# A change to a kernel

A Trainium2 kernel in raw Bass. Each change is traced through the code before it is run; then its result is given, and at the end why.

## The inputs

From the reference program:

~~~python
D_MODEL = 2048
BATCH = 1
SEQ = 256
DEPTH = 1
D_MIX = D_MODEL
D_POOL = D_MIX // 2
POOL_WINDOWS = (2, 4, 8, 16)
N_POOL_GROUPS = len(POOL_WINDOWS)
POOL_GROUP_DIM = D_POOL // N_POOL_GROUPS
D_GLA = D_MIX - D_POOL
GLA_HEADS = 4
GLA_DV = D_GLA // GLA_HEADS
GLA_DK_TOTAL = D_GLA // 2
GLA_DK = GLA_DK_TOTAL // GLA_HEADS
GLA_GATE_RANK = 16
GATE_LOGIT_NORMALIZER = 16.0
CHUNK = 64
D_IN = D_POOL + 2 * GLA_DK_TOTAL + 2 * D_GLA + GLA_GATE_RANK
D_FF = 5632
EPS = 1e-6
DEPTH_2 = 2
HEAD_DIM = 128
N_HEADS_A = D_MODEL // HEAD_DIM
N_KV_A = 4
ROT_DIM = HEAD_DIM // 4
IDX_HEADS = 16
IDX_DIM = 64
IDX_ROT = IDX_DIM // 4
TOPK_MAX = 256
N_HEADS_B = D_MODEL // HEAD_DIM
N_KV_B = 4
BLOCK_Q = 128
PLE_DIM = 256
ROPE_THETA = 500000.0
LN_EPS = 1e-5
N_A_LAYERS = DEPTH_2 // 2
N_B_LAYERS = DEPTH_2 - N_A_LAYERS
ALPHA = (2.0 * DEPTH_2) ** 0.25
BETA = (8.0 * DEPTH_2) ** -0.25
WIDTH_A = N_HEADS_A * HEAD_DIM
KVW_A = N_KV_A * HEAD_DIM
WIDTH_B = N_HEADS_B * HEAD_DIM
def setup_inputs(seed=0):
    out = dict(first_inputs(seed))
    for name, value in second_inputs(seed + 1).items():
        if name != "x":
            out[name + "_2"] = value
    return out
def setup_inputs(seed=0):
    import zlib
    import numpy as np
    out = dict(_drawn_inputs(seed))
    spreads = {}
    factors = {'ffn1_norm': 6.188,
     'mix_norm': 3.862,
     'b_alpha': 8.0,
     'gla_norm': 8.0,
     'ffn2_norm': 8.0,
     'final_norm': 3.204}
    for name, (base, spread) in spreads.items():
        noise = np.random.default_rng([zlib.crc32(name.encode()), seed]).standard_normal(out[name].shape)
        drawn = base * np.exp(spread * noise) if base else spread * noise
        out[name] = __import__('jax').numpy.asarray(drawn.astype(out[name].dtype))
    for name, factor in factors.items():
        out[name] = (out[name] * factor).astype(out[name].dtype)
    return out
~~~

## The kernel

This version passes the check below. Parts that the changes do not touch are left out, as marked.

~~~python
from contextlib import ExitStack
import numpy as np
import concourse.bass as bass
from concourse import mybir
F32 = mybir.dt.float32
F32R = mybir.dt.float32r
I32 = mybir.dt.int32
ALU = mybir.AluOpType
ACT = mybir.ActivationFunctionType
AX = mybir.AxisListType
P = 128
SEQ = 256
TT = SEQ // P
D = 2048
KT = D // P
FF = 5632
NB = 512
HB = NB // 2
CH = 8
SPLIT = 4
EPS = 1e-6
LN_EPS = 1e-5
ALPHA = 4.0 ** 0.25
POOLS = (2, 4, 8, 16)
GH, GDK, GDV, CHUNK = 4, 128, 256, 64
KVH, HD = 4, 128
IH, ID = 16, 64
NSEL = 64
ROT, IROT = 16, 8
FAR = -3.0e38
TAKEN = -3.4e38
MAGIC = 1.5 * 2.0 ** 23
PI = 3.14159265
TWO_PI = (6.28125, 1.9350051879882812e-3, 3.0198e-7)
GAINS = 74
NORMED = ["ffn1_in0", "mix_pool", "ffn2_in0", "a_index"]
CONST = dict(ident=0, tri16=1, suf16=2, causal=3, strict=4, ntri=5, nones=6)
# ... lines 38 to 58 left out
    def __init__(self, name, kind, n, tiles, pair, weights, width=NB):
        self.name, self.kind, self.n, self.tiles = name, kind, n, tiles
        self.pair, self.weights, self.width = pair, weights, width
        self.r0 = self.a0 = 0
        self.before = {}
        self.ahead = []
        self.mid = {}
        self.late = False
        self.need = {}
    def chunk_tiles(self, c):
        if self.kind == "ple":
            return [c % 2]
        if self.tiles == KT:
            return [2 * c, 2 * c + 1]
        return [2 * c, 2 * c + 1] if c < 4 else [4 + c]
class Batch:
    def __init__(self, source, pair, kt, gain=None):
        self.source, self.pair, self.kt, self.gain = source, pair, kt, gain
        self.number = None
def paired_rounds(eng, stage, body):
    first = min(stage.n, 2) if stage.n > 4 else stage.n
    for k in range(first):
        body(k, k)
    if stage.n > first:
        with eng.Fori(0, (stage.n - first) // 2) as i:
            for u in range(2):
                body(i * 2 + (first + u), u)
def build(nc, A, out, upto=None):
    ctx = ExitStack()
    with ctx:
        def sb(name, shape, dt=F32):
            return ctx.enter_context(nc.sbuf_tensor(name, shape, dt))
        def overlaid(*groups):
            made = {}
            longest = max(groups, key=lambda g: sum(int(np.prod(s[1:])) for _, s, _ in g))
            for g in groups:
                if g is longest:
                    continue
                with ExitStack() as local:
                    for n, s, dt in g:
                        made[n] = local.enter_context(nc.sbuf_tensor(n, s, dt))
            for n, s, dt in longest:
                made[n] = sb(n, s, dt)
            return made
        sems = {}
        def sem(name):
            if name not in sems:
                sems[name] = ctx.enter_context(nc.semaphore(name))
            return sems[name]
# ... lines 108 to 124 left out
        bc = ab["bc"]
        sg = sb("sg", [P, 2, TT, HB])
        sgw = sg[:, :, :, :].rearrange("p a t n -> p a (t n)")
# ... lines 128 to 137 left out
        vrow = sb("vrow", [P, P])
        vec = sb("vec", [P, P])
        posi = sb("posi", [P, TT], I32)
        trig = sb("trig", [P, 6, TT, ROT + IROT])
        small = sb("small", [P, 96])
        bn = sb("bn", [P, TT, 4, 6])
        rsum = sb("rsum", [P, 8, 4])
        def const(name):
            return con[:, CONST[name] * P:(CONST[name] + 1) * P]
        ident = const("ident")
        parts = small[:, 0:8].rearrange("p (t n) -> p t n", t=TT)
        ssq, std, rstd = small[:, 8:10], small[:, 10:12], small[:, 12:14]
        eps_c, lneps_c, one_c = small[:, 14:15], small[:, 15:16], small[:, 16:17]
        mv = small[:, 18:22].rearrange("p (t n) -> p t n", t=TT)
# ... lines 152 to 154 left out
        bank = [ctx.enter_context(nc.psum_tensor(f"bank{b}", [P, NB], F32)) for b in range(8)]
        MB = [6, 7, 4, 5]
        def ffn(tag, w_in, w_out, xs, hs):
            w3 = w_in.rearrange("k (s f) -> k s f", s=2)
            got, f0 = [], 0
            for g, n in enumerate((8, 8, 6)):
                got.append(Stage(f"{tag}_in{g}", "ffn_in", n, KT, xs, (w3, 0, f0)))
                got.append(Stage(f"{tag}_out{g}", "ffn_out", 4, 2 * n, hs, (w_out, f0, 0)))
                f0 += n * HB
            return got
        W = A
        stages = ffn("ffn1", W["ffn1_w_in"], W["ffn1_w_out"], "P", "Q")
# ... lines 167 to 196 left out
        GAIN = dict(ffn1=0, mix=16, ffn2=32, final=48, pool=64, gla=72)
        def columns(buf, kt0=0):
            return lambda kt: [buf[:, t, (kt - kt0 + j) * P:(kt - kt0 + j + 1) * P] for j in range(2) for t in range(TT)]
        follows = {"ffn1_out2": ("P", "mix"), "mix_out": ("Q", "ffn2"), "ffn2_out2": ("Q", "final"), "gate0": ("P", None)}
        for n, s in enumerate(stages):
# ... lines 202 to 210 left out
            if s.kind == "head_gate" and nxt:
                for k, blocks in ((2, (0, 1)), (3, (2,)), (4, (3,))):
                    where = s.before if k < s.n else nxt.before
                    where.setdefault(k % s.n, []).extend(
                        Batch(columns(tm), nxt.pair, 4 * blk + 2 * j) for blk in blocks for j in range(2))
            if s.kind == "gate":
                made = [Batch(columns(h), s.pair, kt) for kt in range(0, KT, 2)]
                stages[n - 1].mid = {6: made[:2]}
                s.mid = {1: made[2:4], 3: made[4:6], 5: made[6:8]}
            if s.kind == "ffn_in" and nxt:
                s.hid_pair = nxt.pair
                nxt.before.setdefault(0, []).append(Batch(((s.n - 1) % 2,), nxt.pair, 2 * (s.n - 1)))
            if s.name in follows and nxt:
                pair, gain = follows[s.name]
                for k in range(s.n):
# ... lines 226 to 246 left out
        def batches_of(s, k, peeled):
            got = list(s.before.get(k, [])) if peeled else []
            if s.kind == "ffn_in" and not (peeled and k == 0):
                got.append(("hid", k))
            return got
        def resolve(s, b, u):
            if isinstance(b, Batch):
                return b.number, b.number % 2, b.pair, b.kt, b.gain
            k = b[1]
            return k - 1 + s.hid_batch0, (u - 1 + s.hid_batch0) % 2, s.hid_pair, (k - 1) * 2, None
        def acc(a, t):
            return bank[(a % 2) * 2 + t]
        def acc_par(s, u, t):
            return bank[((s.a0 + u) % 2) * 2 + t]
        uses, count = {}, {b: 0 for b in range(8)}
        def plan(name, m):
            b = MB[m]
            uses[name] = (b, count[b])
            count[b] += 1
# ... lines 266 to 302 left out
        def use(name):
            b, n = uses[name]
            assert emitted[b] == n, name
            emitted[b] += 1
            if n:
                nc.tensor.wait_ge(freed_s[b], n)
            if b in (4, 5) and issued[0]:
                nc.tensor.wait_ge(t_done, issued[0])
            return bank[b]
        def filled(ins, name):
            ins.then_inc(full[uses[name][0]], 1)
        def take(eng, name):
            b, n = uses[name]
            eng.wait_ge(full[b], n + 1)
            return bank[b]
        def release(ins, name):
            ins.then_inc(freed_s[uses[name][0]], 1)
        def wait_freed(eng, name):
            b, n = uses[name]
            eng.wait_ge(freed_s[b], n + 1)
        landed = [sem(f"weights_landed_{c}") for c in range(CH)]
        hi_done, lo_done, chunk_used = sem("weights_hi_done"), sem("weights_lo_done"), sem("chunk_used")
        acc_free = sem("acc_free")
        t_full, t_hi, t_done = sem("transposed"), sem("operand_hi_done"), sem("operand_done")
        silu_done = sem("silu_done")
        ident_in, const_in = sem("ident_in"), sem("const_in")
        LO0, USED0, FREE0 = CH, SPLIT, 2
        def round_before(s, k):
            if k:
                return s.name, k - 1
            q = stages[stages.index(s) - 1]
            return q.name, q.n - 1
        def sums_done(eng, s, k):
            eng.wait_ge(chunk_used, (s.r0 + k) * CH + (CH + USED0))
        def attention_done(eng, stage):
            for t in range(TT):
                wait_freed(eng, f"{'oa' if stage == 'a_out' else 'ob'}{t}_{KVH - 1}")
# ... lines 340 to 354 left out
        UQ, UK, UV = 1024, 1536, 2048
        def cols(t, first, n=P):
            return aq["u"][:, t, first:first + n]
        def narrow_back(pe, src, w, name):
            b = use(name)
            for t in range(TT):
                ins = pe.transpose(b[:, t * w:(t + 1) * w], src[0:w, t * P:(t + 1) * P], ident[0:w, 0:w])
            filled(ins, name)
        def narrow_normed(act, dst, w, name):
            b = take(act, name)
            for t in range(TT):
                ins = act.activation(dst[:, t, :], b[:, t * w:(t + 1) * w], ACT.Copy, scale=rstd[:, t:t + 1])
            release(ins, name)
# ... lines 368 to 370 left out
            def pool_sums(g):
                b = use(f"sum{g}")
                for j in range(2):
                    x = (2 * g + j) * P
                    pe.matmul(b[:, j * SEQ:(j + 1) * SEQ], u[:, 0, x:x + P], band[:, g, 0, :], start=True, stop=False)
                    ins = pe.matmul(b[:, j * SEQ + P:(j + 1) * SEQ], u[:, 1, x:x + P], band[:, g, 1, P:SEQ], start=False, stop=True)
                filled(ins, f"sum{g}")
            def pool_maps(g):
                wait_freed(pe, f"sum{g}")
                b = use(f"y{g}")
                for j in range(2):
                    for i in range(2):
                        ins = pe.matmul(b[:, j * SEQ:(j + 1) * SEQ], wpool[:, g, i, j * P:(j + 1) * P],
                                        pooled[:, g % 2, i, :], start=(i == 0), stop=(i == 1))
                filled(ins, f"y{g}")
            def chunk_states(n):
                t, half = n // 2, n % 2
                rows = slice(half * CHUNK, (half + 1) * CHUNK)
                pe.wait_ge(sem("ktail_done"), t + 1)
                for j in range(2):
                    b = use(f"kv{n}{j}")
                    for hd in (2 * j, 2 * j + 1):
                        ins = pe.matmul(b[:, (hd % 2) * GDV:(hd % 2 + 1) * GDV], u[rows, t, UK + hd * P:UK + (hd + 1) * P],
                                        u[rows, t, UV + hd * GDV:UV + (hd + 1) * GDV], start=True, stop=True)
                    filled(ins, f"kv{n}{j}")
# ... lines 396 to 501 left out
                act.copy(pair_hi["P"][:, kt:kt + 2, :], aq["pool_out"][:, kt:kt + 2, :]).then_inc(sem("pool_split_hi"), 1)
# ... lines 503 to 515 left out
        def gla_heads_out(dve, j):
            dve.wait_ge(acc_free, by_name["mix_gate"].a0 + j + 1 + FREE0)
            for t in range(TT):
                b = take(dve, f"og{t}{j}")
                for i in range(2):
                    hd = 2 * j + i
                    v_ = slice(hd * GDV, (hd + 1) * GDV)
                    ins = dve.scalar_tensor_tensor(tm[:, t, v_], b[:, i * GDV:(i + 1) * GDV], orstd[:, t * 4 + hd:t * 4 + hd + 1],
                                                   tm[:, t, 1024 + hd * GDV:1024 + (hd + 1) * GDV], ALU.mult, ALU.mult)
                release(ins, f"og{t}{j}")
# ... lines 526 to 574 left out
                dve.tensor_tensor(pair_lo["P"][:, kt:kt + 2, :], aq["pool_out"][:, kt:kt + 2, :],
                                  pair_hi["P"][:, kt:kt + 2, :].bitcast(F32), ALU.subtract).then_inc(sem("pool_split"), 1)
# ... lines 577 to 580 left out
        AK, AV, AI = 2048, 2560, 3072
        def group_of(first, gate, stage, k):
            if stage == first and k:
                return k - 1
            return KVH - 1 if stage == gate and k == 0 else None
        def index_use(n):
            return n // 8, n % 8 // 2 * 2, n % 2
        def index_step(stage, k, c):
            i = k * CH + c - 6 if stage == "a_kv" and c >= 0 else -1
            return range(2 * i, 2 * i + 2) if 0 <= i < 8 else ()
        def attention_a_pe(pe, stage, k, c):
# ... lines 592 to 611 left out
            for n in index_step(stage, k, c):
                t, pair0, half = index_use(n)
                S = P * (t + 1)
# ... lines 615 to 639 left out
            if c == 2:
                for t in range(TT):
                    wait_freed(pe, f"ka{t}")
                for t, name, i0, n in ((0, "l0", 0, 4), (1, "l10", 0, 2), (1, "l11", 2, 2)):
                    wait_freed(pe, f"qa{t}_{g}")
                    S = P * (t + 1)
# ... lines 646 to 667 left out
        def attention_a_act(act, stage, k, c):
# ... lines 669 to 679 left out
            for n in index_step(stage, k, c):
                S = P * (n // 8 + 1)
# ... lines 682 to 737 left out
        def attention_a_dve(dve, link, stage, k, c):
# ... lines 739 to 753 left out
            for n in index_step(stage, k, c):
                t, pair0, half = index_use(n)
                S = P * (t + 1)
# ... lines 757 to 770 left out
            if turns:
                t = turns[0]
                S = P * (t + 1)
# ... lines 774 to 817 left out
        PAIRS = ((0, 0), (1, 0), (1, 1))
        BK, BV = 2048, 2560
        def unit(i):
            places = [aq["unit_q"][:, n, :] for n in range(4)] + [ae["unit_e"][:, n, :] for n in range(5)]
            return places[3 * i:3 * i + 3]
        def last_group(stage, k):
            if stage == "b_gate" and k < 2:
                return KVH - 2 + k
            return k - 2 if stage == "b_q" and k >= 2 else None
# ... lines 827 to 919 left out
            def masked(dst, src, what):
                pool.tensor_tensor(dst.rearrange("p (a b) -> p a b", a=4), src.rearrange("p (a b) -> p a b", a=4),
                                   strict, ALU.mult).then_inc(sem(what), 1)
# ... lines 923 to 931 left out
        def beside_pe(pe, stage, k, c):
            if (stage, k, c) == ("ffn1_in0", 0, 7):
                pe.wait_ge(sem("vrow_in"), 80)
                filled(pe.transpose(use("gains")[:, 0:GAINS], vrow[0:GAINS, :], ident[0:GAINS, 0:GAINS]), "gains")
            gla_pe(pe, stage, k, c)
            attention_a_pe(pe, stage, k, c)
            attention_b_pe(pe, stage, k, c)
        def beside_act(act, stage, k, c):
            if (stage, k, c) == ("ffn1_in0", 0, 7):
                release(act.copy(vec[:, KT:GAINS], take(act, "gains")[:, KT:GAINS]), "gains")
                wait_freed(act, "gains")
            gla_act(act, stage, k, c)
            attention_a_act(act, stage, k, c)
            attention_b_act(act, stage, k, c)
        def beside_dve(dve, link, stage, k, c):
            if (stage, k, c) == ("ffn1_in0", 0, 7):
                wait_freed(dve, "gains")
                dve.memset(vrow[:, :], 1.0).then_inc(sem("ones_done"), 1)
            gla_dve(dve, link, stage, k, c)
            attention_a_dve(dve, link, stage, k, c)
            attention_b_dve(dve, link, stage, k, c)
        def gain_rows(eng, name, row, what):
            v = A[name] if len(A[name].shape) == 1 else A[name].rearrange("a n -> (a n)")
            v = v.rearrange("(r n) -> r n", n=P)
            eng.dma_start(vrow[row:row + v.shape[0], :], v).then_inc(sem(what), 16)
        block = ctx.enter_context(nc.Block())
        @block.sync
        def _(sp):
            xv = A["x"].rearrange("a (t p) n -> p (a t) n", p=P)
            for s in stages:
                w, k0, n0 = s.weights
                def load(k, u):
                    for c in range(CH):
                        tiles = s.chunk_tiles(c)
                        lo, n = k0 + tiles[0] * P, len(tiles) * P
                        if s is stages[0] and isinstance(k, int) and k == 0 and c % 2 == 0:
                            x_ = slice(c // 2 * NB, (c // 2 + 1) * NB)
                            sp.dma_start(h[:, :, x_], xv[:, :, x_]).then_inc(sem(f"x_in_{c // 2}"), 16)
                        sp.wait_ge(lo_done, (s.r0 + k) * CH + (c + 1))
                        col = n0 + (c // 2) * NB if s.kind == "ple" else n0 + k * NB
                        for i in range(2):
# ... lines 973 to 978 left out
                            else:
                                src = w[lo:lo + P, bass.ds(col + i * HB, HB)]
                                dst = raw[:, c, 0, i * HB:(i + 1) * HB]
                            sp.dma_start(dst, src).then_inc(landed[c], 16)
                paired_rounds(sp, s, load)
            view = out.rearrange("a (t p) n -> p (a t) n", p=P)
            for k in range(4):
                if last.kind == "gate":
                    sp.wait_ge(acc_free, FREE0 + last.a0 + k + 1)
                elif k == 0:
                    sp.wait_ge(acc_free, FREE0 + a)
                sp.dma_start(view[:, :, k * NB:(k + 1) * NB], h[:, :, k * NB:(k + 1) * NB]).then_inc(sem("stored"), 16)
            sp.wait_ge(sem("stored"), 64)
        @block.gpsimd
        def _(pool):
            for name, row in (("mix_norm", 16), ("ffn2_norm", 32), ("final_norm", 48), ("pool_scale", 64), ("gla_norm", 72)):
                gain_rows(pool, name, row, "vrow_in")
            pool.dma_start(con[:, P:], A["consts"][:, P:]).then_inc(const_in, 16)
            pool.dma_start(posi[:, :], A["positions_2"].rearrange("a (t p) -> p (a t)", p=P),
                           allow_slow_non_contiguous=True).then_inc(sem("pos_in"), 16)
            pool.dma_start(ab["walpha"][0:16, :], A["w_alpha"]).then_inc(sem("pool_in"), 16)
            pool.dma_start(ab["balpha"][0:1, :], A["b_alpha"]).then_inc(sem("pool_in"), 16)
            pool.dma_start(ae["band"][:, :, :, :], A["band"]).then_inc(sem("pool_in"), 16)
            pool.dma_start(ae["wpool"][:, :, :, :], A["w_pool"].rearrange("g (c p) d -> p g c d", p=P)).then_inc(sem("pool_in"), 16)
            if "a_index" in by_name:
                pool.wait_ge(chunk_used, by_name["mix_out"].r0 * CH + 1 + USED0)
                pool.dma_start(bc[:, 0, :], A["final_norm"].partition_broadcast(P)).then_inc(sem("final_in"), 16)
            if "a_kv" in by_name:
                mixer_a_pool(pool)
            for i, nm in enumerate(("a_out", "b_out")):
# ... lines 1009 to 1011 left out
                pool.dma_start(ae["ptm"][:, :, :], A["p_2"][i].rearrange("a (t p) n -> p (a t) n", p=P)).then_inc(sem("p_in"), 16)
                pool.dma_start(bc[:, 0, :], A["ln_g_2"][i].partition_broadcast(P)).then_inc(sem(f"ln_in_{i}"), 16)
                pool.dma_start(bc[:, 1, :], A["ln_b_2"][i].partition_broadcast(P)).then_inc(sem(f"ln_in_{i}"), 16)
                if i == 0 and "b_kv" in by_name:
                    mixer_b_pool(pool)
        @block.tensor
        def _(pe):
            pe.sem_inc(chunk_used, USED0)
            def transposes(s, b, u):
# ... lines 1021 to 1024 left out
                if not isinstance(b, Batch) or number >= 2:
                    pe.wait_ge(t_done, number - 1)
                if emitted[4 + parity]:
                    pe.wait_ge(freed_s[4 + parity], emitted[4 + parity])
# ... lines 1029 to 1039 left out
            def source_wait(s, b):
                if s.name == "mix_out":
                    for t in range(TT):
                        wait_freed(pe, f"og{t}{b.kt // 4 - 2}")
                elif b.kt % 4 == 0:
                    if s.kind in ("ple", "gate"):
                        pe.wait_ge(sem(f"normed_{s.name[-1]}"), b.kt // 4 + 1)
                    else:
                        pe.wait_ge(sem(f"x_in_{b.kt // 4}"), 16)
            def middle_wait(s, k):
                pe.wait_ge(acc_free, s.a0 + k + FREE0)
                if s.kind == "ln_out" and k == 1:
                    pe.wait_ge(sem("p_in"), 16 * (1 if s.name == "a_out" else 2))
# ... lines 1053 to 1073 left out
            def prev_of(s):
                return stages[stages.index(s) - 1]
# ... lines 1076 to 1078 left out
            for s in stages:
# ... lines 1080 to 1082 left out
                def round_(k, u):
                    peeled = isinstance(k, int)
                    if s.kind != "ple":
                        pe.wait_ge(acc_free, s.a0 + k + 1)
                    dst = [acc_par(s, u, t) for t in range(TT)]
                    tiles = [kt for c in range(CH) for kt in s.chunk_tiles(c)]
                    for c in range(CH):
                        for b in s.mid.get(c, []) if peeled and k == 0 else []:
                            source_wait(s, b)
                            transposes(s, b, u)
                        if c == 4:
                            todo = batches_of(s, k, peeled)
                            if peeled and s.before.get(k):
                                middle_wait(s, k)
                            for b in todo:
                                transposes(s, b, u)
                        if s.kind == "ple":
                            j = c // 2
                            dst = [acc(s.a0 + j, t) for t in range(TT)]
                            if c % 2 == 0:
                                pe.wait_ge(acc_free, s.a0 + j + 1)
                        if peeled and k == 0:
                            if s.name == "mix_out" and c < 4:
                                pe.wait_ge(sem("pool_split"), c + 1)
                            pe.wait_ge(t_done, s.need[c])
                        ins = multiply(s, k, u, c, dst, tiles[0], 1 if s.kind == "ple" else tiles[-1])
                        ins.then_inc(chunk_used, 1)
                        if peeled:
                            beside_pe(pe, s.name, k, c)
                paired_rounds(pe, s, round_)
        @block.scalar
        def _(act):
# ... lines 1115 to 1117 left out
            act.copy(one_c, eps_c)
            def split_hi(s, k, c, n):
                act.wait_ge(landed[c], (s.r0 + k) * 32 + 32)
                act.wait_ge(chunk_used, (s.r0 + k) * CH + (c + 1))
                w = s.width
                act.copy(whi[:, c % SPLIT, 0:n, 0:w], raw[:, c, 0:n, 0:w]).then_inc(hi_done, 1)
            def operand_hi(s, b, u):
                number, parity, pair, kt, gain = resolve(s, b, u)
                act.wait_ge(t_full, number + 1)
                src = bank[4 + parity]
                dst = pair_hi[pair]
                if gain is None:
                    act.copy(dst[:, bass.ds(kt, 2), :], src[:, :].rearrange("p (j n) -> p j n", j=2)).then_inc(t_hi, 1)
                else:
                    for j in range(2):
                        g = GAIN["gla"] + j if gain == "gla" else gain + kt + j
                        ins = act.activation(dst[:, kt + j, :], src[:, j * SEQ:(j + 1) * SEQ], ACT.Copy, scale=vec[:, g:g + 1])
                    ins.then_inc(t_hi, 1)
            squared = [0]
            def squares(blk):
                if squared[0]:
                    act.wait_ge(sem("squares_done"), squared[0])
                squared[0] += 1
                for t in range(TT):
                    ins = act.activation(sgw[:, t, :], h[:, t, blk * NB:(blk + 1) * NB], ACT.Square,
                                         accum_out=parts[:, t, blk:blk + 1])
                ins.then_inc(sem("squares_done"), 1)
            def root(n):
                act.wait_ge(sem("sumsq_done"), n + 1)
                act.activation(std, ssq, ACT.Sqrt, bias=eps_c, scale=1.0 / D).then_inc(sem("root_done"), 1)
                act.wait_ge(sem("rstd_done"), n + 1)
            def evacuate(s, k, u):
# ... lines 1150 to 1160 left out
                elif s.kind == "narrow":
                    sums_done(act, s, k)
                    w = s.width
                    act.copy((ab["rt"] if s.name == "mix_decay" else ae["ikt"])[0:w, :], pair[0][0:w, 0:SEQ]).then_inc(acc_free, 1)
                elif s.kind == "project":
                    sums_done(act, s, k)
                    width = s.width
                    for t in range(TT):
                        func, dst = placed(s, k, t)
                        scale = rstd[:, t:t + 1] if s.name[0] != "b" else 1.0
                        ins = act.activation(dst, pair[t][:, 0:width], func, scale=scale)
                    ins.then_inc(acc_free, 1)
                elif s.kind in ("gate", "head_gate"):
                    sums_done(act, s, k)
                    act.wait_ge(acc_free, full_at - 1 + FREE0)
                    for t in range(TT):
                        if s.kind == "gate":
# ... lines 1178 to 1182 left out
            def placed(s, k, t):
                if s.name == "mix_gate":
                    return ACT.Silu, tm[:, t, 1024 + k * NB:1024 + (k + 1) * NB]
                buf, first = dict(mix_pool=(aq["u"], 0), mix_qk=(aq["u"], 1024), mix_v=(aq["u"], 2048),
                                  a_index=(ap["a_proj"], 3072), a_kv=(ap["a_proj"], 2048), a_q=(ap["a_proj"], 0),
                                  b_kv=(aq["b_proj"], 2048), b_q=(aq["b_proj"], 0))[s.name]
                return ACT.Copy, buf[:, t, first + k * NB:first + (k + 1) * NB]
            def ple_out(s, j):
                act.wait_ge(chunk_used, s.r0 * CH + 2 * (j + 1) + USED0)
                for t in range(TT):
                    ins = act.copy(tm[:, t, j * NB:(j + 1) * NB], acc(s.a0 + j, t)[:, :])
                ins.then_inc(acc_free, 1)
            def first_half(s, k, peeled):
                for c in range(4):
                    split_hi(s, k, c, 1 if s.kind == "ple" else 2)
                    if s.kind == "gate" and isinstance(k, int) and k == 0 and c < 2:
                        ple_out(stages[stages.index(s) - 1], c + 2)
                    if isinstance(k, int) and k == 0:
                        for b in (s.ahead if c == 0 else []) + ([] if s.late else s.mid.get(c, [])):
                            operand_hi(s, b, 0)
                    if peeled and s.r0 + k:
                        beside_act(act, *round_before(s, k), c + 4)
            release(act.copy(vec[:, 0:KT], take(act, "vec")[:, 0:KT]), "vec")
            wait_freed(act, "vec")
            s0 = stages[0]
            first_half(s0, 0, True)
            for n, s in enumerate(stages):
                nxt = stages[n + 1] if n + 1 < len(stages) else None
                def second_half(k, u):
                    peeled = isinstance(k, int)
                    for b in s.mid[3] if s.late and peeled and k == 0 else []:
                        operand_hi(s, b, u)
                    for c in range(4, CH):
                        split_hi(s, k, c, 1 if s.kind == "ple" or s.tiles == 12 else 2)
                        for b in s.mid.get(c, []) if peeled and k == 0 else []:
                            operand_hi(s, b, u)
                        if s.kind == "ple" and c == 5:
                            act.wait_ge(sem("mean_var_done"), 1 if s.name == "ple0" else 2)
                            act.activation(std, mv[:, :, 1], ACT.Sqrt, bias=lneps_c).then_inc(sem("ln_root_done"), 1)
                        if s.kind == "ple" and c in (5, 7):
                            ple_out(s, c // 2 - 2)
                        if s is s0 and peeled and k == 0:
                            act.wait_ge(sem(f"x_in_{c - 4}"), 16)
                            squares(c - 4)
                        if peeled:
                            beside_act(act, s.name, k, c - 4)
                    for b in batches_of(s, k, peeled):
                        operand_hi(s, b, u)
                def round_(k, u):
                    peeled = isinstance(k, int)
                    second_half(k, u)
                    if not (peeled and k == s.n - 1):
                        first_half(s, k + 1, peeled)
                    elif nxt is not None:
                        first_half(nxt, 0, peeled)
                    if peeled and k == 0 and s.name in NORMED:
                        root(NORMED.index(s.name))
                    if s.kind != "ple":
                        evacuate(s, k, u)
                    if s is s0 and peeled and k == 1:
                        act.wait_ge(sem("trig_args"), 1)
                        act.activation(trig[:, 3, :, :], trig[:, 2, :, :], ACT.Sin)
                        act.activation(trig[:, 4, :, :], trig[:, 2, :, :], ACT.Sin, scale=0.5).then_inc(sem("trig_done"), 1)
                paired_rounds(act, s, round_)
        @block.vector
        def _(dve):
# ... lines 1249 to 1252 left out
            def link(ins):
                stepped[0] += 1
                ins.then_inc(steps, 1)
                dve.wait_ge(steps, stepped[0])
            def split_lo(s, k, c, n):
                dve.wait_ge(hi_done, (s.r0 + k) * CH + (c + 1))
                w = s.width
                dve.tensor_tensor(wlo[:, c % SPLIT, 0:n, 0:w], raw[:, c, 0:n, 0:w], whi[:, c % SPLIT, 0:n, 0:w].bitcast(F32),
                                  ALU.subtract).then_inc(lo_done, 1)
            def operand_lo(s, b, u):
                number, parity, pair, kt, gain = resolve(s, b, u)
                dve.wait_ge(t_hi, number + 1)
                src, hi_, lo_ = bank[4 + parity], pair_hi[pair], pair_lo[pair]
                if gain is None:
                    dve.tensor_tensor(lo_[:, bass.ds(kt, 2), :], src[:, :].rearrange("p (j n) -> p j n", j=2),
                                      hi_[:, bass.ds(kt, 2), :].bitcast(F32), ALU.subtract).then_inc(t_done, 1)
                else:
                    for j in range(2):
                        g = GAIN["gla"] + j if gain == "gla" else gain + kt + j
                        ins = dve.scalar_tensor_tensor(lo_[:, kt + j, :], src[:, j * SEQ:(j + 1) * SEQ], vec[:, g:g + 1],
                                                       hi_[:, kt + j, :].bitcast(F32), ALU.mult, ALU.subtract)
                    ins.then_inc(t_done, 1)
            def rms(n):
                dve.wait_ge(sem("squares_done"), 4 * n + 4)
                dve.tensor_reduce(ssq, parts, AX.X, ALU.add).then_inc(sem("sumsq_done"), 1)
                dve.wait_ge(sem("root_done"), n + 1)
                dve.reciprocal(rstd, std).then_inc(sem("rstd_done"), 1)
                dve.wait_ge(sem("rstd_done"), n + 1)
            def evacuate(s, k, u):
                pair = [acc_par(s, u, t) for t in range(TT)]
                at_ = s.a0 + k + 1
                if s.kind == "ffn_in":
                    dve.wait_ge(silu_done, silu_before(s) + k + 1)
                    for t in range(TT):
                        ins = dve.scalar_tensor_tensor(hid[:, u, t, :], pair[t][:, HB:NB], rstd[:, t:t + 1],
                                                       sg[:, u, t, :], ALU.mult, ALU.mult)
                    ins.then_inc(acc_free, 1)
                elif s.kind in ("ffn_out", "mix_out", "ln_out"):
                    sums_done(dve, s, k)
                    for t in range(TT):
# ... lines 1293 to 1295 left out
                        else:
                            c = 0.5 if s.kind == "ffn_out" else 1.0
                            ins = dve.scalar_tensor_tensor(hb, pair[t][:, :], c, hb, ALU.mult, ALU.add)
                    ins.then_inc(acc_free, 1)
                    if s.kind == "ln_out":
                        dve.wait_ge(acc_free, at_ + FREE0)
                        for t in range(TT):
                            ins = dve.bn_stats(bn[:, t, k, :], h[:, t, k * NB:(k + 1) * NB])
                        link(ins)
                elif s.kind == "head_gate":
                    dve.wait_ge(silu_done, silu_before(s) + k + 1)
                    for t in range(TT):
                        o = tm[:, t, k * NB:(k + 1) * NB]
                        ins = dve.tensor_tensor(o, o, sgw[:, t, :], ALU.mult)
                    ins.then_inc(acc_free, 1)
                elif s.kind == "gate":
                    dve.wait_ge(silu_done, silu_before(s) + k + 1)
                    for t in range(TT):
                        ins = dve.tensor_tensor(sgw[:, t, :], sgw[:, t, :], tm[:, t, k * NB:(k + 1) * NB], ALU.mult)
                    link(ins)
                    for t in range(TT):
                        hb = h[:, t, k * NB:(k + 1) * NB]
                        ins = dve.tensor_tensor(hb, hb, sgw[:, t, :], ALU.add)
                    ins.then_inc(acc_free, 1)
            def silu_before(s):
                return sum(q.n for q in stages[:stages.index(s)] if q.kind in ("ffn_in", "gate", "head_gate"))
            PLE, GATES = ("ple0", "ple1"), ("gate0", "gate1")
            def norm_block(i, k):
                cols = slice(k * NB, (k + 1) * NB)
                for t in range(TT):
                    ins = dve.scalar_tensor_tensor(h[:, t, cols], h[:, t, cols], mv[:, t, 0:1], bc[:, 0, cols],
                                                   ALU.subtract, ALU.mult)
                link(ins)
                for t in range(TT):
                    ins = dve.scalar_tensor_tensor(h[:, t, cols], h[:, t, cols], rstd[:, t:t + 1], bc[:, 1, cols],
                                                   ALU.mult, ALU.add)
                ins.then_inc(sem(f"normed_{i}"), 1)
            def layer_norm_start():
                link(dve.bn_aggr(mv[:, 0, :], bn[:, 0, :, :]))
                dve.bn_aggr(mv[:, 1, :], bn[:, 1, :, :]).then_inc(sem("mean_var_done"), 1)
            def layer_norm_root(i):
                dve.wait_ge(sem("ln_root_done"), i + 1)
                link(dve.reciprocal(rstd, std))
                dve.wait_ge(sem(f"ln_in_{i}"), 32)
            def first_half(s, k, peeled):
                for c in range(4):
                    if s.kind == "gate" and isinstance(k, int) and k == 0 and c in (1, 3):
                        norm_block(GATES.index(s.name), (c + 1) // 2)
                    split_lo(s, k, c, 1 if s.kind == "ple" else 2)
                    if isinstance(k, int) and k == 0:
                        for b in (s.ahead if c == 0 else []) + ([] if s.late else s.mid.get(c, [])):
                            operand_lo(s, b, 0)
                    if peeled and s.r0 + k:
                        beside_dve(dve, link, *round_before(s, k), c + 4)
                if s.kind == "gate" and isinstance(k, int) and k == 0:
                    norm_block(GATES.index(s.name), 3)
            dve.memset(eps_c, EPS)
            dve.memset(lneps_c, LN_EPS).then_inc(sem("cleared"), 1)
            s0 = stages[0]
            wait_freed(dve, "vec")
            first_half(s0, 0, True)
            for n, s in enumerate(stages):
# ... lines 1358 to 1360 left out
                def round_(k, u):
                    peeled = isinstance(k, int)
                    if peeled:
                        beside_dve(dve, link, s.name, k, -1)
                    if s.kind == "ple":
                        layer_norm_start()
                    for b in s.mid[3] if s.late and peeled and k == 0 else []:
                        operand_lo(s, b, u)
                    for c in range(4, CH):
                        split_lo(s, k, c, 1 if s.kind == "ple" or s.tiles == 12 else 2)
                        for b in s.mid.get(c, []) if peeled and k == 0 else []:
                            operand_lo(s, b, u)
                        if s.kind == "ple" and c == 5:
                            layer_norm_root(PLE.index(s.name))
                            norm_block(PLE.index(s.name), 0)
                        if peeled:
                            beside_dve(dve, link, s.name, k, c - 4)
                    for b in batches_of(s, k, peeled):
                        operand_lo(s, b, u)
                    if not (peeled and k == s.n - 1):
                        first_half(s, k + 1, peeled)
                    elif nxt is not None:
                        first_half(nxt, 0, peeled)
                    if peeled and k == 0 and s.name in NORMED:
                        rms(NORMED.index(s.name))
                    evacuate(s, k, u)
                    if s is s0 and peeled and k == 0:
                        angles(dve, link)
                paired_rounds(dve, s, round_)
    return stages
_INS = ['x', 'ffn1_norm', 'ffn1_w_in', 'ffn1_w_out', 'mix_norm', 'w_in_mix', 'w_pool', 'pool_scale', 'w_alpha',
# ... lines 1392 to 1394 left out
_ONE_LAYER = {'ffn1_w_in', 'ffn1_w_out', 'w_in_mix', 'w_pool', 'w_alpha', 'w_out_mix', 'ffn2_w_in', 'ffn2_w_out',
              'w_in_a_2', 'w_o_a_2', 'w_in_b_2', 'w_o_b_2'}
def kernel(**inputs):
# ... lines 1398 to 1405 left out
    for name, a in given.items():
        arrays[f"in_{name}_dram"] = a
        ap = nc.dram_tensor(f"in_{name}_dram", a.shape, _mybir.dt.from_np(a.dtype), kind="ExternalInput").ap()
        args[name] = ap[0] if name in _ONE_LAYER else ap
    out = nc.dram_tensor("out_0_dram", (1, SEQ, D), _mybir.dt.float32, kind="ExternalOutput").ap()
# ... lines 1411 to 1413 left out
~~~

## The check

Each version is built for the chip and then run in the instruction-level simulator with its race detector on. The run must end, and the outputs must be finite and agree with the reference within bounds. A version can fail by a data race, a semaphore race, a deadlock, NaN or inf, wrong values, a read of memory that it has not written, or a refusal by the build. The simulator fills memory that was never written with NaN and refuses most reads of bytes that still belong to an earlier tile.

## Change 1, to the kernel above

~~~diff
--- before.py
+++ after.py
@@ -141,6 +141,7 @@
         trig = sb("trig", [P, 6, TT, ROT + IROT])
         small = sb("small", [P, 96])
         bn = sb("bn", [P, TT, 4, 6])
+        lnv = sb("lnv", [P, 2, 2, KT])
         rsum = sb("rsum", [P, 8, 4])
         def const(name):
             return con[:, CONST[name] * P:(CONST[name] + 1) * P]
@@ -214,9 +215,9 @@
                     where.setdefault(k % s.n, []).extend(
                         Batch(columns(tm), nxt.pair, 4 * blk + 2 * j) for blk in blocks for j in range(2))
             if s.kind == "gate":
-                made = [Batch(columns(h), s.pair, kt) for kt in range(0, KT, 2)]
-                stages[n - 1].mid = {6: made[:2]}
-                s.mid = {1: made[2:4], 3: made[4:6], 5: made[6:8]}
+                made = [Batch(columns(h), s.pair, kt, ("norm", int(s.name[-1]))) for kt in range(0, KT, 2)]
+                stages[n - 1].mid = {5: made[:2]}
+                s.mid = {c: made[c + 2:c + 3] for c in range(CH - 2)}
             if s.kind == "ffn_in" and nxt:
                 s.hid_pair = nxt.pair
                 nxt.before.setdefault(0, []).append(Batch(((s.n - 1) % 2,), nxt.pair, 2 * (s.n - 1)))
@@ -996,6 +997,10 @@
             pool.dma_start(con[:, P:], A["consts"][:, P:]).then_inc(const_in, 16)
             pool.dma_start(posi[:, :], A["positions_2"].rearrange("a (t p) -> p (a t)", p=P),
                            allow_slow_non_contiguous=True).then_inc(sem("pos_in"), 16)
+            for i in range(2):
+                for j, nm in enumerate(("ln_g_2", "ln_b_2")):
+                    pool.dma_start(lnv[:, i, j, :], A[nm][i].rearrange("(k p) -> p k", p=P),
+                                   allow_slow_non_contiguous=True).then_inc(sem("norm_columns_in"), 16)
             pool.dma_start(ab["walpha"][0:16, :], A["w_alpha"]).then_inc(sem("pool_in"), 16)
             pool.dma_start(ab["balpha"][0:1, :], A["b_alpha"]).then_inc(sem("pool_in"), 16)
             pool.dma_start(ae["band"][:, :, :, :], A["band"]).then_inc(sem("pool_in"), 16)
@@ -1121,12 +1126,22 @@
                 act.wait_ge(chunk_used, (s.r0 + k) * CH + (c + 1))
                 w = s.width
                 act.copy(whi[:, c % SPLIT, 0:n, 0:w], raw[:, c, 0:n, 0:w]).then_inc(hi_done, 1)
+            normed = [0]
             def operand_hi(s, b, u):
                 number, parity, pair, kt, gain = resolve(s, b, u)
                 act.wait_ge(t_full, number + 1)
                 src = bank[4 + parity]
                 dst = pair_hi[pair]
-                if gain is None:
+                if isinstance(gain, tuple):
+                    scaled = sgw[:, parity, :]
+                    for j in range(2):
+                        g, c_ = (lnv[:, gain[1], i, kt + j:kt + j + 1] for i in range(2))
+                        ins = act.activation(scaled[:, j * SEQ:(j + 1) * SEQ], src[:, j * SEQ:(j + 1) * SEQ], ACT.Identity, scale=g, bias=c_)
+                    ins.then_inc(sem("norm_scaled"), 1)
+                    normed[0] += 1
+                    act.wait_ge(sem("norm_scaled"), normed[0])
+                    act.copy(dst[:, kt:kt + 2, :], scaled.rearrange("p (j n) -> p j n", j=2)).then_inc(t_hi, 1)
+                elif gain is None:
                     act.copy(dst[:, bass.ds(kt, 2), :], src[:, :].rearrange("p (j n) -> p j n", j=2)).then_inc(t_hi, 1)
                 else:
                     for j in range(2):
@@ -1188,6 +1203,7 @@
                                   b_kv=(aq["b_proj"], 2048), b_q=(aq["b_proj"], 0))[s.name]
                 return ACT.Copy, buf[:, t, first + k * NB:first + (k + 1) * NB]
             def ple_out(s, j):
+                act.wait_ge(acc_free, s.a0 + j + FREE0)
                 act.wait_ge(chunk_used, s.r0 * CH + 2 * (j + 1) + USED0)
                 for t in range(TT):
                     ins = act.copy(tm[:, t, j * NB:(j + 1) * NB], acc(s.a0 + j, t)[:, :])
@@ -1198,10 +1214,13 @@
                     if s.kind == "gate" and isinstance(k, int) and k == 0 and c < 2:
                         ple_out(stages[stages.index(s) - 1], c + 2)
                     if isinstance(k, int) and k == 0:
-                        for b in (s.ahead if c == 0 else []) + ([] if s.late else s.mid.get(c, [])):
+                        for b in (s.ahead if c == 0 else []) + ([] if s.late or s.kind == "gate" else s.mid.get(c, [])):
                             operand_hi(s, b, 0)
                     if peeled and s.r0 + k:
                         beside_act(act, *round_before(s, k), c + 4)
+                if s.kind == "gate" and isinstance(k, int) and k == 0:
+                    for b in s.mid[0] + s.mid[1]:
+                        operand_hi(s, b, 0)
             release(act.copy(vec[:, 0:KT], take(act, "vec")[:, 0:KT]), "vec")
             wait_freed(act, "vec")
             s0 = stages[0]
@@ -1214,13 +1233,14 @@
                         operand_hi(s, b, u)
                     for c in range(4, CH):
                         split_hi(s, k, c, 1 if s.kind == "ple" or s.tiles == 12 else 2)
-                        for b in s.mid.get(c, []) if peeled and k == 0 else []:
+                        for b in s.mid.get(c - 2 if s.kind == "gate" else c, []) if peeled and k == 0 else []:
                             operand_hi(s, b, u)
-                        if s.kind == "ple" and c == 5:
+                        if s.kind == "ple" and c == 4:
+                            ple_out(s, 0)
                             act.wait_ge(sem("mean_var_done"), 1 if s.name == "ple0" else 2)
                             act.activation(std, mv[:, :, 1], ACT.Sqrt, bias=lneps_c).then_inc(sem("ln_root_done"), 1)
-                        if s.kind == "ple" and c in (5, 7):
-                            ple_out(s, c // 2 - 2)
+                        if s.kind == "ple" and c == 6:
+                            ple_out(s, 1)
                         if s is s0 and peeled and k == 0:
                             act.wait_ge(sem(f"x_in_{c - 4}"), 16)
                             squares(c - 4)
@@ -1230,6 +1250,10 @@
                         operand_hi(s, b, u)
                 def round_(k, u):
                     peeled = isinstance(k, int)
+                    if s.kind == "ln_out" and k == 2:
+                        act.preload_act_table_set("sqrt_and_others")
+                        if s.name == "a_out":
+                            act.wait_ge(sem("norm_columns_in"), 64)
                     second_half(k, u)
                     if not (peeled and k == s.n - 1):
                         first_half(s, k + 1, peeled)
@@ -1263,7 +1287,10 @@
                 number, parity, pair, kt, gain = resolve(s, b, u)
                 dve.wait_ge(t_hi, number + 1)
                 src, hi_, lo_ = bank[4 + parity], pair_hi[pair], pair_lo[pair]
-                if gain is None:
+                if isinstance(gain, tuple):
+                    dve.tensor_tensor(lo_[:, kt:kt + 2, :], sgw[:, parity, :].rearrange("p (j n) -> p j n", j=2),
+                                      hi_[:, kt:kt + 2, :].bitcast(F32), ALU.subtract).then_inc(t_done, 1)
+                elif gain is None:
                     dve.tensor_tensor(lo_[:, bass.ds(kt, 2), :], src[:, :].rearrange("p (j n) -> p j n", j=2),
                                       hi_[:, bass.ds(kt, 2), :].bitcast(F32), ALU.subtract).then_inc(t_done, 1)
                 else:
@@ -1309,6 +1336,12 @@
                         ins = dve.tensor_tensor(o, o, sgw[:, t, :], ALU.mult)
                     ins.then_inc(acc_free, 1)
                 elif s.kind == "gate":
+                    i, cols_ = int(s.name[-1]), slice(k * NB, (k + 1) * NB)
+                    dve.wait_ge(sem(f"ln_in_{i}"), 32)
+                    for j, op in enumerate((ALU.mult, ALU.add)):
+                        for t in range(TT):
+                            ins = dve.tensor_tensor(h[:, t, cols_], h[:, t, cols_], bc[:, j, cols_], op)
+                        link(ins)
                     dve.wait_ge(silu_done, silu_before(s) + k + 1)
                     for t in range(TT):
                         ins = dve.tensor_tensor(sgw[:, t, :], sgw[:, t, :], tm[:, t, k * NB:(k + 1) * NB], ALU.mult)
@@ -1321,14 +1354,9 @@
                 return sum(q.n for q in stages[:stages.index(s)] if q.kind in ("ffn_in", "gate", "head_gate"))
             PLE, GATES = ("ple0", "ple1"), ("gate0", "gate1")
             def norm_block(i, k):
-                cols = slice(k * NB, (k + 1) * NB)
-                for t in range(TT):
-                    ins = dve.scalar_tensor_tensor(h[:, t, cols], h[:, t, cols], mv[:, t, 0:1], bc[:, 0, cols],
-                                                   ALU.subtract, ALU.mult)
-                link(ins)
-                for t in range(TT):
-                    ins = dve.scalar_tensor_tensor(h[:, t, cols], h[:, t, cols], rstd[:, t:t + 1], bc[:, 1, cols],
-                                                   ALU.mult, ALU.add)
+                for t in range(TT):
+                    hb = h[:, t, k * NB:(k + 1) * NB]
+                    ins = dve.tensor_scalar(hb, hb, mv[:, t, 0:1], rstd[:, t:t + 1], ALU.subtract, ALU.mult)
                 ins.then_inc(sem(f"normed_{i}"), 1)
             def layer_norm_start():
                 link(dve.bn_aggr(mv[:, 0, :], bn[:, 0, :, :]))
@@ -1336,19 +1364,19 @@
             def layer_norm_root(i):
                 dve.wait_ge(sem("ln_root_done"), i + 1)
                 link(dve.reciprocal(rstd, std))
-                dve.wait_ge(sem(f"ln_in_{i}"), 32)
             def first_half(s, k, peeled):
                 for c in range(4):
                     if s.kind == "gate" and isinstance(k, int) and k == 0 and c in (1, 3):
-                        norm_block(GATES.index(s.name), (c + 1) // 2)
+                        norm_block(GATES.index(s.name), 2 + c // 2)
                     split_lo(s, k, c, 1 if s.kind == "ple" else 2)
                     if isinstance(k, int) and k == 0:
-                        for b in (s.ahead if c == 0 else []) + ([] if s.late else s.mid.get(c, [])):
+                        for b in (s.ahead if c == 0 else []) + ([] if s.late or s.kind == "gate" else s.mid.get(c, [])):
                             operand_lo(s, b, 0)
                     if peeled and s.r0 + k:
                         beside_dve(dve, link, *round_before(s, k), c + 4)
                 if s.kind == "gate" and isinstance(k, int) and k == 0:
-                    norm_block(GATES.index(s.name), 3)
+                    for b in s.mid[0] + s.mid[1]:
+                        operand_lo(s, b, 0)
             dve.memset(eps_c, EPS)
             dve.memset(lneps_c, LN_EPS).then_inc(sem("cleared"), 1)
             s0 = stages[0]
@@ -1364,15 +1392,18 @@
                         beside_dve(dve, link, s.name, k, -1)
                     if s.kind == "ple":
                         layer_norm_start()
+                        split_lo(s, k, 4, 1)
+                        layer_norm_root(PLE.index(s.name))
+                        norm_block(PLE.index(s.name), 0)
                     for b in s.mid[3] if s.late and peeled and k == 0 else []:
                         operand_lo(s, b, u)
                     for c in range(4, CH):
-                        split_lo(s, k, c, 1 if s.kind == "ple" or s.tiles == 12 else 2)
-                        for b in s.mid.get(c, []) if peeled and k == 0 else []:
+                        if s.kind != "ple" or c > 4:
+                            split_lo(s, k, c, 1 if s.kind == "ple" or s.tiles == 12 else 2)
+                        for b in s.mid.get(c - 2 if s.kind == "gate" else c, []) if peeled and k == 0 else []:
                             operand_lo(s, b, u)
-                        if s.kind == "ple" and c == 5:
-                            layer_norm_root(PLE.index(s.name))
-                            norm_block(PLE.index(s.name), 0)
+                        if s.kind == "ple" and c == 7:
+                            norm_block(PLE.index(s.name), 1)
                         if peeled:
                             beside_dve(dve, link, s.name, k, c - 4)
                     for b in batches_of(s, k, peeled):
~~~

### Trace

1. The hunks in diff order.
 - `lnv` [P,2,2,16] F32 is new: 2·2·16·4 = 256 bytes per partition.
 - The gate batches get gain `("norm", i)`. The ple `mid` key moves from 6 to 5, and the gate `mid` becomes keys 0..5 with one batch each.
 - Four Pool DMAs fill `lnv`, each adding 16 to `norm_columns_in`.
 - `operand_hi` gets a tuple branch through `sgw[:, parity, :]` and `norm_scaled`.
 - `ple_out` waits on `acc_free`, and its calls for blocks 0 and 1 move to c=4 and c=6.
 - ACT operand places for the gate move: `mid[0]+mid[1]` after the first half, `mid[c-2]` at c=4..7.
 - ACT `round_` for ln_out k=2 preloads a table set and waits for `norm_columns_in` 64.
 - `operand_lo` reads `sgw`. Gate evacuation applies `bc` rows to `h`.
 - `norm_block` becomes one `tensor_scalar`, and the `ln_in` wait moves to the gate evacuation.
 - DVE ple order changes: split 4, root, block 0 early, and block 1 at c=7. Blocks 2 and 3 go at gate c=1 and c=3.

2. Arithmetic. The old `norm_block` wrote (h−mean)·g and then ·rstd + b. The new one writes (h−mean)·rstd to `h`. The operand gets `ACT.Identity, scale=g, bias=c_`; after the transpose the partition is the column, so `lnv[:, i, 0, kt+j]` is g at column (kt+j)·128+p. The load `"(k p) -> p k"` places exactly that, with j=0 for `ln_g_2` and j=1 for `ln_b_2`. The residual gets `h*bc[0]` and then `+bc[1]` in the evacuation. Operand and residual both equal the old value.

3. Is `lnv` loaded before its first read? Four DMAs at 16 give 64, and ACT waits for 64 at a_out k=2, before ple0. The total needs every DMA. The first read is in ple0 at c=5, and the order holds for gate1 too. The rows are `A[nm][i]`, already used as a 1-D view by `partition_broadcast`.

4. Batch coverage. `made` has 8 entries. Ple has made[0], made[1]; `made[c+2:c+3]` for c=0..5 gives made[2]..made[7]. ACT and DVE take made[2], made[3] after the first half, then `mid.get(c - 2)` for c=4..7 gives made[4]..made[7]. PE takes mid[0]..mid[5] at c=0..5. All three have one order. Numbering and `need` are in left-out lines; nothing printed contradicts that they follow this order.

5. Who else uses `sgw[:, parity]`? Question: can ACT overwrite it before DVE has read it for batch n−2? PE does `pe.wait_ge(t_done, number - 1)` before transposing batch n. That means batch n−2's `operand_lo` is complete, and ACT writes only after `t_full` n+1. Closed. Within ACT, the copy to `pair_hi` waits for `norm_scaled`, incremented by the second half's activation, so the same-engine read-after-write has a semaphore.

6. Next writer of `sgw`: the gate activation of round 0. It comes after `sums_done(act, s, k)`, all eight chunks of that round, and chunk 7 waits for `t_done` at `s.need[7]`, its own operand batch. Earlier users are the head_gate evacuations, whose `acc_free` increments precede the whole ln_out stage. Free at ple c=5.

7. The `acc_free` order with ln_out's a0 = A and ple's a0 = B = A+4. `ple_out(0)` moved ahead of the `mean_var_done` wait that used to put it after DVE's last ln_out evacuation. The added line waits for `acc_free` ≥ B+2, exactly the value after that evacuation (at_+FREE0 = A+4+2). Then ACT adds B+3. `ple_out(1)` waits for B+3, its own result; blocks 2 and 3 likewise. The increments stay in order, so no semaphore race.

8. Deadlock in ple. ACT c=4: `split_hi` 4 needs ple chunk 0, then `ple_out(0)` needs chunks 0 and 1 (`chunk_used` r0·8+2+4). PE chunks 0, 1 need `acc_free` B+1 and lo 0, 1 from the previous first half. DVE meanwhile evacuates ln_out, runs `layer_norm_start`, and `split_lo` 4 needs only ACT's split 4. ACT then waits for `mean_var_done`, given; `ln_root_done` follows; DVE runs block 0 and `normed` = 1.
 PE c=4 waits for B+3, given by `ple_out(0)`. PE c=5 transposes made[0], made[1] after `normed` ≥ 1; ACT c=5 and DVE c=5 process them. PE c=6 waits for B+4, given by `ple_out(1)` at ACT c=6, which needs chunks 2, 3 only. No cycle.
 DVE's split of chunk 4 is issued once: the loop skips it with `if s.kind != "ple" or c > 4`, so `lo_done` counts stay right.

9. Deadlock in the gate's first round, with N = made[0]'s number. PE c=0: made[2] needs `normed` ≥ 2 (block 1 at DVE ple c=7) and `t_done` ≥ N+1. PE c=1: made[3] needs N+2; both come from ple's c=5. PE c=2: made[4] needs `normed` ≥ 3 (gate c=1) and `t_done` ≥ N+3, that is made[2], processed after the first halves, whose splits 0..3 need only ple chunks. PE c=4: made[6] needs `normed` ≥ 4 (gate c=3) and made[4], taken at ACT/DVE c=4 after gate chunk 0. PE c=5: made[7] needs made[5], taken at c=5 after chunk 1. Chunks 6 and 7 need made[6], made[7] at ACT c=6, 7, whose splits need chunks 2, 3. It runs through.

10. Question: does the evacuation change `h` before PE has transposed it? Round k multiplies columns k·512.. before waiting for `silu_done`. DVE reaches round 0's evacuation after all `operand_lo` calls; each waited for `t_hi`, which followed `t_full`, so all eight transposes of `h` are complete. Read-after-write on `norm_block`'s output: made[6]'s `t_hi` follows `normed` ≥ 4, so DVE has a chain to block 3. Each of the two passes is closed by `link(ins)`. The later add comes after another `link`.

11. Removed waits: `link` between the two old norm passes is needless with one instruction; `ln_in` 32 returns in the evacuation before the first `bc` read. `norm_block` reads `mv` after the `ln_root_done` chain and `rstd` after `link`.

12. `bc` is now read until gate end. Can the layer-1 load overwrite it during gate0? The wait before that load is in left-out lines. The load sits in the b_out iteration, alongside `ptm`. If it waits on attention B's outputs, these depend on `h` after gate0 over all contraction columns, so it lies behind. What shares `ab`'s bytes is not printed.

13. Operand legality: Identity reads PSUM, writes F32 SBUF, with [P,1] scale and bias, which the Trainium skill allows. `tensor_scalar` takes two [P,1] pointers of one dtype, fp32, exactly in place. The DVE `tensor_tensor` inputs all start at partition 0, so the quadrant hang does not arise. Whether `preload_act_table_set` accepts that name rests on the builder; no printed line refutes it. Growth is 256 bytes; the total cannot be formed.

14. Weighing: no fault follows from printed lines. The riskiest access is the scratch `sgw[:, parity, :]`, closed by `pe.wait_ge(t_done, number - 1)`; next is the longer life of `bc`, with its wait unseen. The forecast is a pass.

Verdict before the run: it passes the check (chance of passing: 80 in 100).

### Result

The version passed the check.

## Why change 1 passed

A near version failed with a semaphore race:

~~~text
SemaphoreRace: Activation (I-19137) increments semaphore 127:acc_free from 100 to 101 and is not ordered after DVE (I-22624)'s wait for it >= 100, which can be met by DVE (I-22622) (incremented it to 100) and also by this update: on hardware the wait may pass after either.
~~~

From that version to this one:

~~~diff
--- before.py
+++ after.py
@@ -1204,4 +1204,5 @@
                 return ACT.Copy, buf[:, t, first + k * NB:first + (k + 1) * NB]
             def ple_out(s, j):
+                act.wait_ge(acc_free, s.a0 + j + FREE0)
                 act.wait_ge(chunk_used, s.r0 * CH + 2 * (j + 1) + USED0)
                 for t in range(TT):
~~~

The fragile place is the early `ple_out(s, 0)`. In the earlier passing kernel it ran at `c == 5`, after ACT's wait for `mean_var_done`, which DVE increments only after its last `ln_out` evacuation and `bn_stats`. The change moves it to `c == 4`, ahead of that wait.

Its remaining wait, on `chunk_used`, needs only ple chunks 0 and 1. For those PE waits for `acc_free` at `s.a0 + j + 1` with j = 0, one short of the count that the last `ln_out` evacuation produces. So ACT could increment while DVE still stood at `dve.wait_ge(acc_free, at_ + FREE0)`, and that wait would no longer prove that the new `h` had landed before `bn_stats`.

The near version's message shows this: ACT's increment from 100 to 101 is not ordered after DVE's wait for >= 100, which DVE (I-22622) is meant to meet. Likely these are `ple_out(s, 0)` and the last `ln_out` evacuation of one layer, with ple's `a0` equal to 98.

The one differing line, `act.wait_ge(acc_free, s.a0 + j + FREE0)`, holds ACT until 98 + 0 + 2 = 100. DVE's increment then always precedes ACT's. The rule on waits that two increments can meet comes from the message, as do the counts 100 and 101; the value 98 is worked out from them with the code's formulas, since the lines that set `a0` are left out.

The trace in hindsight. The forecast was right. Step 7 decided it: it named the lost cover of `mean_var_done`, matched B+2 with A+4+2, and gave the added wait as the reason. One clause of step 6 is false, though harmless: the last `head_gate` increment does not precede the whole `ln_out` stage. PE starts that stage's round 0 at `s.a0 + k + 1`, one short of that increment, and DVE runs `first_half(nxt, 0, peeled)` before that evacuation. The increment is only sure to have come by `middle_wait` at `c == 4` of round 0, still long before ple, so the step's conclusion holds.

The pass settles, for the simulator, the doubts about `preload_act_table_set`, the space for `lnv` and the longer life of `bc`. Step 12 rested on left-out lines for the `b_out` load's wait, and step 4 for batch numbering and `need`. Step 13 left the preload call to the builder. None of this was run on a chip.

To carry over. When an increment of a counter shared by two engines is moved ahead of a wait on another semaphore, check whether that wait was what ordered it after the other engine's increment. If so, look for something else that orders the moved increment after that one, such as a wait for the exact preceding count in front of it.
